# Finer-grained first weight loads and a re-spaced activation load schedule in the opening FFN matmul group

A Trainium2 kernel in Tile, reviewed for correctness before it was run.

## The reference

~~~python
import math
import jax, jax.numpy as jnp
from jax import lax
import numpy as np
D_MODEL = 2048
BATCH = 1
SEQ = 256
DEPTH = 1
MEM_LEN = 256
D_FF = 5632
POOL_GROUPS = 4
POOL_GROUP_DIM = 128
POOL_WIDTH = POOL_GROUPS * POOL_GROUP_DIM
POOL_WINDOWS = (2, 4, 8, 16)
FOX_HEADS = 16
FOX_HEAD_DIM = 64
FOX_WIDTH = FOX_HEADS * FOX_HEAD_DIM
MEM_HEADS = 4
MEM_HEAD_DIM = 128
MEM_WIDTH = MEM_HEADS * MEM_HEAD_DIM
N_BRANCHES = 3
GATE_WIDTH = N_BRANCHES * D_MODEL
Q_BLOCK = 128
EPS = 1e-6
IN_SPLITS = (POOL_WIDTH, FOX_WIDTH, FOX_WIDTH, FOX_WIDTH, FOX_HEADS, MEM_WIDTH, GATE_WIDTH)
IN_WIDTH = sum(IN_SPLITS)
kernel_name = "hybrid_pool_fox_memxattn_macaron"
def rmsnorm(x, g):
    xf = x.astype(jnp.float32)
    y = xf * lax.rsqrt(jnp.mean(xf * xf, axis=-1, keepdims=True) + EPS)
    return (y * g.astype(jnp.float32)).astype(x.dtype)
def swiglu_half_ffn(x, norm_g, w_gate_up, w_down):
    h = rmsnorm(x, norm_g)
    gate, up = jnp.split(h @ w_gate_up, 2, axis=-1)
    return 0.5 * ((jax.nn.silu(gate) * up) @ w_down)
def causal_window_mean(u, w):
    S = u.shape[1]
    cs = jnp.cumsum(u.astype(jnp.float32), axis=1)
    lagged = jnp.pad(cs, ((0, 0), (w, 0), (0, 0)))[:, :S]
    count = jnp.minimum(jnp.arange(1, S + 1), w).astype(jnp.float32)
    return ((cs - lagged) / count[None, :, None]).astype(u.dtype)
def pool_mixer(u, pool_w, pool_scale):
    B, S, _ = u.shape
    groups = u.reshape(B, S, POOL_GROUPS, POOL_GROUP_DIM)
    pooled = jnp.stack([causal_window_mean(groups[:, :, g], POOL_WINDOWS[g])
                        for g in range(POOL_GROUPS)], axis=2)
    mixed = jnp.einsum('bsgc,gcd->bsgd', pooled - groups, pool_w)
    return mixed.reshape(B, S, POOL_WIDTH) * pool_scale
def forgetting_attention(q, k, v, log_f):
    B, S, H, Dh = q.shape
    c = jnp.cumsum(log_f, axis=1).transpose(0, 2, 1)
    scale = Dh ** -0.5
    outs = []
    for i in range(S // Q_BLOCK):
        q0, q1 = i * Q_BLOCK, (i + 1) * Q_BLOCK
        logits = jnp.einsum('bqhd,bkhd->bhqk', q[:, q0:q1], k[:, :q1]).astype(jnp.float32) * scale
        logits = logits + c[:, :, q0:q1, None] - c[:, :, None, :q1]
        causal = (q0 + jnp.arange(Q_BLOCK))[:, None] >= jnp.arange(q1)[None, :]
        logits = jnp.where(causal[None, None], logits, -jnp.inf)
        p = jax.nn.softmax(logits, axis=-1).astype(v.dtype)
        outs.append(jnp.einsum('bhqk,bkhd->bqhd', p, v[:, :q1]))
    return jnp.concatenate(outs, axis=1)
def memory_attention(q, k, v):
    scale = q.shape[-1] ** -0.5
    logits = jnp.einsum('bshd,bmhd->bhsm', q, k).astype(jnp.float32) * scale
    p = jax.nn.softmax(logits, axis=-1).astype(v.dtype)
    return jnp.einsum('bhsm,bmhd->bshd', p, v)
def setup_inputs(seed: int = 0) -> dict:
    key = jax.random.key(seed)
    ks = jax.random.split(key, 24)
    nrm = lambda k, shape, fan_in: jax.random.normal(k, shape, jnp.float32) * fan_in ** -0.5
    gain = lambda k, shape: 1.0 + 0.1 * jax.random.normal(k, shape, jnp.float32)
    L = DEPTH
    return {
        "x": jax.random.normal(ks[0], (BATCH, SEQ, D_MODEL), jnp.float32),
        "mem": jax.random.normal(ks[1], (BATCH, MEM_LEN, D_MODEL), jnp.float32),
        "ffn1_norm": gain(ks[2], (L, D_MODEL)),
        "ffn1_w_gate_up": nrm(ks[3], (L, D_MODEL, 2 * D_FF), D_MODEL),
        "ffn1_w_down": nrm(ks[4], (L, D_FF, D_MODEL), D_FF),
        "mix_norm": gain(ks[5], (L, D_MODEL)),
        "mem_norm": gain(ks[6], (L, D_MODEL)),
        "w_in": nrm(ks[7], (L, D_MODEL, IN_WIDTH), D_MODEL),
        "b_forget": 2.0 + 0.1 * jax.random.normal(ks[8], (L, FOX_HEADS), jnp.float32),
        "pool_w": nrm(ks[9], (L, POOL_GROUPS, POOL_GROUP_DIM, POOL_GROUP_DIM), POOL_GROUP_DIM),
        "pool_scale": gain(ks[10], (L, POOL_WIDTH)),
        "w_pool_up": nrm(ks[11], (L, POOL_WIDTH, D_MODEL), POOL_WIDTH),
        "fox_q_norm": gain(ks[12], (L, FOX_HEAD_DIM)),
        "fox_k_norm": gain(ks[13], (L, FOX_HEAD_DIM)),
        "w_fox_o": nrm(ks[14], (L, FOX_WIDTH, D_MODEL), FOX_WIDTH),
        "w_mem_kv": nrm(ks[15], (L, D_MODEL, 2 * MEM_WIDTH), D_MODEL),
        "mem_q_norm": gain(ks[16], (L, MEM_HEAD_DIM)),
        "mem_k_norm": gain(ks[17], (L, MEM_HEAD_DIM)),
        "w_mem_o": nrm(ks[18], (L, MEM_WIDTH, D_MODEL), MEM_WIDTH),
        "w_out": nrm(ks[19], (L, D_MODEL, D_MODEL), D_MODEL),
        "ffn2_norm": gain(ks[20], (L, D_MODEL)),
        "ffn2_w_gate_up": nrm(ks[21], (L, D_MODEL, 2 * D_FF), D_MODEL),
        "ffn2_w_down": nrm(ks[22], (L, D_FF, D_MODEL), D_FF),
    }
def reference(x, mem, ffn1_norm, ffn1_w_gate_up, ffn1_w_down, mix_norm, mem_norm, w_in,
              b_forget, pool_w, pool_scale, w_pool_up, fox_q_norm, fox_k_norm, w_fox_o,
              w_mem_kv, mem_q_norm, mem_k_norm, w_mem_o, w_out,
              ffn2_norm, ffn2_w_gate_up, ffn2_w_down):
    B, S, _ = x.shape
    M = mem.shape[1]
    split_idx = list(np.cumsum(IN_SPLITS)[:-1])
    for l in range(DEPTH):
        x = x + swiglu_half_ffn(x, ffn1_norm[l], ffn1_w_gate_up[l], ffn1_w_down[l])
        h = rmsnorm(x, mix_norm[l])
        u_pool, q_f, k_f, v_f, f_logit, q_m, gate_logit = jnp.split(h @ w_in[l], split_idx, axis=-1)
        y_pool = pool_mixer(u_pool, pool_w[l], pool_scale[l]) @ w_pool_up[l]
        q_f = rmsnorm(q_f.reshape(B, S, FOX_HEADS, FOX_HEAD_DIM), fox_q_norm[l])
        k_f = rmsnorm(k_f.reshape(B, S, FOX_HEADS, FOX_HEAD_DIM), fox_k_norm[l])
        v_f = v_f.reshape(B, S, FOX_HEADS, FOX_HEAD_DIM)
        log_f = jax.nn.log_sigmoid(f_logit.astype(jnp.float32) + b_forget[l].astype(jnp.float32))
        y_fox = forgetting_attention(q_f, k_f, v_f, log_f).reshape(B, S, FOX_WIDTH) @ w_fox_o[l]
        k_m, v_m = jnp.split(rmsnorm(mem, mem_norm[l]) @ w_mem_kv[l], 2, axis=-1)
        q_m = rmsnorm(q_m.reshape(B, S, MEM_HEADS, MEM_HEAD_DIM), mem_q_norm[l])
        k_m = rmsnorm(k_m.reshape(B, M, MEM_HEADS, MEM_HEAD_DIM), mem_k_norm[l])
        v_m = v_m.reshape(B, M, MEM_HEADS, MEM_HEAD_DIM)
        y_mem = memory_attention(q_m, k_m, v_m).reshape(B, S, MEM_WIDTH) @ w_mem_o[l]
        g_pool, g_fox, g_mem = jnp.split(jax.nn.sigmoid(gate_logit), N_BRANCHES, axis=-1)
        merged = g_pool * y_pool + g_fox * y_fox + g_mem * y_mem
        x = x + merged @ w_out[l]
        x = x + swiglu_half_ffn(x, ffn2_norm[l], ffn2_w_gate_up[l], ffn2_w_down[l])
    return x
_drawn_inputs = setup_inputs
def setup_inputs(seed=0):
    import zlib
    import numpy as np
    out = dict(_drawn_inputs(seed))
    spreads = {}
    factors = {'mem_norm': 7.967,
     'b_forget': 44.968,
     'fox_q_norm': 4.115,
     'fox_k_norm': 3.579,
     'mem_q_norm': 8.0,
     'mem_k_norm': 8.0,
     'pool_scale': 5.07,
     'ffn2_norm': 5.899}
    for name, (base, spread) in spreads.items():
        noise = np.random.default_rng([zlib.crc32(name.encode()), seed]).standard_normal(out[name].shape)
        drawn = base * np.exp(spread * noise) if base else spread * noise
        out[name] = __import__('jax').numpy.asarray(drawn.astype(out[name].dtype))
    for name, factor in factors.items():
        out[name] = (out[name] * factor).astype(out[name].dtype)
    return out
~~~

## The kernel before

This version passed the check below.

~~~python
from collections import deque
from contextlib import ExitStack
import concourse.bass as bass
import concourse.tile as tile
from concourse import mybir
from concourse._compat import with_exitstack
from concourse.masks import make_identity
F32 = mybir.dt.float32
F32R = mybir.dt.float32r
I32 = mybir.dt.int32
AF = mybir.ActivationFunctionType
ALU = mybir.AluOpType
AX = mybir.AxisListType
P = 128
T = 2
S = 256
D = 2048
KD = D // P
FF = 5632
NFC = FF // 512
DOWN = (2, 5, 8, 11, 14)
MIXED = (3, 0, 4, 1, 5, 2, 6, 7)
KF = FF // P
EPS = 1e-6
WINDOWS = (2, 4, 8, 16)
MASKED = -1e30
MAGIC = float(0x5F3759DF)
@with_exitstack
def hybrid_layer(
    ctx: ExitStack,
    tc: tile.TileContext,
    x,
    mem,
    ffn1_norm,
    ffn1_w_gate_up,
    ffn1_w_down,
    mix_norm,
    mem_norm,
    w_in,
    b_forget,
    pool_w,
    pool_scale,
    w_pool_up,
    fox_q_norm,
    fox_k_norm,
    w_fox_o,
    w_mem_kv,
    mem_q_norm,
    mem_k_norm,
    w_mem_o,
    w_out,
    ffn2_norm,
    ffn2_w_gate_up,
    ffn2_w_down,
    out,
):
    nc = tc.nc
    PSUM = bass.MemoryType.PSUM
    cp = ctx.enter_context(tc.tile_pool(name="cp", bufs=1))
    pp = ctx.enter_context(tc.tile_pool(name="pg", bufs=30))
    wp = ctx.enter_context(tc.tile_pool(name="wp", bufs=3))
    tp = ctx.enter_context(tc.tile_pool(name="tp", bufs=8))
    st = ctx.enter_context(tc.tile_pool(name="st", bufs=2))
    mp = ctx.enter_context(tc.tile_pool(name="mp", bufs=8, space=PSUM))
    dp = ctx.enter_context(tc.tile_pool(name="dp", bufs=1, space=bass.MemoryType.DRAM))
    side = deque()
    pause = [lambda: None]
    def tick():
        if side:
            side.popleft()()
    def drain():
        while side:
            tick()
    def page(shape, dtype, name):
        return pp.tile([P, *shape], dtype, tag="p", name=name)
    def pages(n, shape, dtype, name):
        return [page(shape, dtype, name) for _ in range(n)]
    def bank(name):
        return mp.tile([P, 512], F32, tag="m", name=name)
    def temp(shape, name, dtype=F32):
        return tp.tile([P, *shape], dtype, tag="t", name=name)
    def aux(shape, name):
        return mp.tile([P, *shape], F32, tag="m", name=name)
    xv = x[0].rearrange("(t p) d -> p t d", p=P)
    xc = pages(4, [T, 512], F32, "xc")
    def load_x(c0, n):
        tc.keep_in_program_order(
            nc.sync.dma_start(out=xc[c0 // 512][:, :, c0 % 512 : c0 % 512 + n], in_=xv[:, :, c0 : c0 + n])
        )
    load_x(0, 256)
    rows0 = cp.tile([16, P], F32, name="rows0")
    nc.scalar.dma_start(out=rows0, in_=ffn1_norm[0].rearrange("(k p) -> k p", p=P))
    warm = temp([512], "warm")
    nc.gpsimd.memset(warm, 0.0)
    act = st.tile([P, 1], F32, tag="act", name="act", bufs=1)
    nc.scalar.activation(act, warm[:, :1], AF.Silu)
    pwarm = aux([512], "pwarm")
    for _ in range(2):
        nc.tensor.matmul(pwarm, warm[:, :P], warm, start=True, stop=True)
    ident = cp.tile([P, P], F32, name="ident")
    make_identity(nc, ident)
    cols0 = cp.tile([P, 16], F32, name="cols0")
    pcols0 = aux([16], "pcols0")
    nc.tensor.transpose(pcols0, rows0, ident[:16, :16])
    nc.vector.tensor_copy(cols0, pcols0)
    tri = cp.tile([P, S], F32, name="tri")
    nc.gpsimd.memset(tri, 1.0)
    nc.gpsimd.affine_select(
        out=tri, in_=tri, pattern=[[1, S]], compare_op=ALU.is_ge, fill=0.0, base=0, channel_multiplier=-1
    )
    mask = cp.tile([P, P], F32, name="mask")
    nc.gpsimd.memset(mask, 0.0)
    nc.gpsimd.affine_select(
        out=mask, in_=mask, pattern=[[-1, P]], compare_op=ALU.is_ge, fill=MASKED, base=0, channel_multiplier=1
    )
    inv = cp.tile([P, 16], F32, name="inv")
    nc.gpsimd.iota(
        inv, pattern=[[1, 16]], base=1, channel_multiplier=0, allow_small_or_imprecise_dtypes=True
    )
    cols = cp.tile([P, 56], F32, name="cols")
    bforget = cp.tile([P, 16], F32, name="bforget")
    rows = cp.tile([56, P], F32, name="rows")
    def small_loads():
        nc.vector.reciprocal(inv, inv)
        for i, g in enumerate((mix_norm, mem_norm, ffn2_norm)):
            nc.scalar.dma_start(out=rows[16 * i : 16 * i + 16, :], in_=g[0].rearrange("(k p) -> k p", p=P))
        nc.scalar.dma_start(out=rows[48:52, :], in_=pool_scale[0].rearrange("(k p) -> k p", p=P))
        for i, g in enumerate((fox_q_norm, fox_k_norm)):
            for r in range(2):
                nc.scalar.dma_start(out=rows[52 + i : 53 + i, 64 * r : 64 * r + 64], in_=g)
        for i, g in enumerate((mem_q_norm, mem_k_norm)):
            nc.scalar.dma_start(out=rows[54 + i : 55 + i, :], in_=g)
        nc.scalar.dma_start(out=bforget, in_=b_forget[0].partition_broadcast(P))
    def small_cols():
        pcols = aux([56], "pcols")
        nc.tensor.transpose(pcols, rows, ident[:56, :56])
        nc.vector.tensor_copy(cols, pcols)
    G_FFN1 = cols0
    G_MIX, G_MEM, G_FFN2 = (cols[:, 16 * i : 16 * i + 16] for i in range(3))
    G_POOL = cols[:, 48:52]
    G_FQ, G_FK, G_MQ, G_MK = (cols[:, 52 + i : 53 + i] for i in range(4))
    def rsqrt(ss, n, scale, name):
        v = st.tile([P, n], F32, tag=f"v{n}", name=name + "v")
        nc.vector.tensor_scalar(v, ss, scale, EPS, ALU.mult, ALU.add)
        y = st.tile([P, n], F32, tag=f"y{n}", name=name + "y", bufs=3)
        a = st.tile([P, n], F32, tag=f"a{n}", name=name + "a")
        ai = a.bitcast(I32)
        nc.vector.tensor_scalar(ai, v.bitcast(I32), 1, None, ALU.logical_shift_right)
        nc.vector.tensor_scalar(y.bitcast(I32), ai, -1.0, MAGIC, ALU.mult, ALU.add)
        for _ in range(3):
            nc.vector.tensor_tensor(a, y, y, ALU.mult)
            nc.vector.scalar_tensor_tensor(a, a, -0.5, v, ALU.mult, ALU.mult)
            nc.vector.scalar_tensor_tensor(y, a, 1.5, y, ALU.add, ALU.mult)
        return y
    def split(dst, j0, nj, src, gain=None):
        h, lo = dst[:, j0 : j0 + nj, 0, :], dst[:, j0 : j0 + nj, 1, :]
        if gain is None:
            nc.scalar.activation(h, src, AF.Copy)
            nc.vector.tensor_tensor(lo, src, h.bitcast(F32), ALU.subtract)
        else:
            nc.scalar.activation(h, src, AF.Copy, scale=gain)
            nc.vector.scalar_tensor_tensor(lo, src, gain, h.bitcast(F32), ALU.mult, ALU.subtract)
    def to_lhs_part(tiles, jj, src, gains, name):
        dst = page([2, 2, S], F32R, name)
        tiles.append(dst)
        ps = aux([2, S], name)
        for j in range(2):
            for t in range(T):
                k = 2 * jj + j
                nc.tensor.transpose(ps[:, j, t * P : (t + 1) * P], src(t)[:, k * P : (k + 1) * P], ident)
        if gains is None or isinstance(gains, float):
            split(dst, 0, 2, ps, gains)
        else:
            for j in range(2):
                k = 2 * jj + j
                split(dst, j, 1, ps[:, j : j + 1, :], gains[:, k : k + 1])
    def to_lhs(tiles, src, gains, name):
        return [lambda jj=jj: to_lhs_part(tiles, jj, src, gains, name) for jj in range(2)]
    def lhs_of(tiles):
        return lambda k, part, t: tiles[k // 2][:, k % 2, part, t * P : (t + 1) * P]
    def form_page(forms, tiles, j):
        xp = tiles[j]
        v, f = temp([2, S], "fv"), temp([4, P], "ff")
        nc.vector.tensor_tensor(v, xp[:, :, 0, :].bitcast(F32), xp[:, :, 1, :].bitcast(F32), ALU.add)
        a12, a22, a11, a21 = (v[:, kk, t * P : (t + 1) * P] for kk in range(2) for t in range(T))
        nc.vector.tensor_tensor(f[:, 0, :], a21, a22, ALU.subtract)
        nc.vector.tensor_tensor(f[:, 1, :], f[:, 0, :], a11, ALU.subtract)
        nc.vector.tensor_tensor(f[:, 2, :], a11, a21, ALU.subtract)
        nc.vector.tensor_tensor(f[:, 3, :], f[:, 1, :], a12, ALU.add)
        dst = page([2, 4, P], F32R, "form")
        nc.scalar.activation(dst[:, 0, :, :], f, AF.Copy)
        nc.vector.tensor_tensor(dst[:, 1, :, :], f, dst[:, 0, :, :].bitcast(F32), ALU.subtract)
        forms[j] = dst
    def parts(n):
        return (
            wp.tile([P, n], F32R, tag="wh", name="wh", bufs=5),
            wp.tile([P, n], F32R, tag="wl", name="wl", bufs=5),
        )
    def cut(dst, src):
        nc.scalar.activation(dst[0], src, AF.Copy)
        nc.vector.tensor_tensor(dst[1], src, dst[0].bitcast(F32), ALU.subtract)
    def add_product(ps, sides, wt, col, start, stop):
        for q, (part, i) in enumerate(((0, 0), (1, 0), (0, 1))):
            nc.tensor.matmul(
                ps, sides[part], wt[i][:, col : col + 512], start=start and q == 0, stop=stop and q == 2
            )
    def pair_group(w, c0, c1, lhs, forms, order, seven=None, hook=None):
        seven = list(forms) if seven is None else seven
        at = [i for i, u in enumerate(order) if u in seven]
        acc, terms = {}, {}
        def into(key, last):
            if key not in acc:
                acc[key] = bank("mm")
                return acc[key], True, last
            return acc[key], False, last
        for i, u in enumerate(order):
            end = i == len(order) - 1
            if hook:
                hook(i, u)
            raw = wp.tile([P, 2, 2, 512], F32, tag="raw", name="raw")
            for n, cc in enumerate((c0, c1)):
                nc.sync.dma_start(
                    out=raw[:, n, :, :],
                    in_=w[2 * u * P : (2 * u + 2) * P, cc : cc + 512].rearrange("(k p) c -> p k c", p=P),
                )
            if u not in seven:
                for n in range(2):
                    wt = parts(1024)
                    cut(wt, raw[:, n, :, :].rearrange("p k c -> p (k c)"))
                    for t in range(T):
                        for kk in range(2):
                            ps, start, stop = into((t, n), end and kk == 1)
                            add_product(ps, [lhs(2 * u + kk, q, t) for q in range(2)], wt, kk * 512, start, stop)
                    if not at or i > at[-1] or 1 < i < at[0]:
                        tick()
                continue
            last = i == at[-1]
            s = raw.rearrange("p n k c -> p (n k) c")
            plain = parts(1024)
            cut(plain, s[:, 0:2, :].rearrange("p s c -> p (s c)"))
            ta, tb = page([2, 512], F32, "ta"), page([2, 512], F32, "tb")
            nc.vector.tensor_tensor(ta, s[:, 3:4, :].to_broadcast([P, 2, 512]), s[:, 1:3, :], ALU.add)
            ha = (page([1024], F32R, "hah"), page([1024], F32R, "hal"))
            cut(ha, ta.rearrange("p s c -> p (s c)"))
            plain2 = parts(512)
            cut(plain2, s[:, 2, :])
            nc.vector.tensor_tensor(tb[:, 0, :], ta[:, 0, :], s[:, 2, :], ALU.add)
            nc.vector.tensor_tensor(tb[:, 1, :], tb[:, 0, :], s[:, 0, :], ALU.add)
            hb = (page([1024], F32R, "hbh"), page([1024], F32R, "hbl"))
            cut(hb, tb.rearrange("p s c -> p (s c)"))
            fm = lambda m: [forms[u][:, q, m, :] for q in range(2)]
            xq = lambda kk, t: [lhs(2 * u + kk, q, t) for q in range(2)]
            for key, sides, wt, col in (
                ("p1", xq(1, 0), plain, 512),
                ((0, 0), xq(0, 0), plain, 0),
                ("p5", fm(0), ha, 0),
                ("p7", fm(2), ha, 512),
                ((0, 1), fm(3), plain2, 0),
                ("p6", fm(1), hb, 0),
                ((1, 0), xq(0, 1), hb, 512),
            ):
                ps, start, stop = into(key, last if isinstance(key, str) else end)
                add_product(ps, sides, wt, col, start, stop)
            if last:
                a, u3, u4, v = (temp([512], n) for n in ("ua", "u3", "u4", "uv"))
                nc.scalar.activation(a, acc["p1"], AF.Copy)
                nc.vector.tensor_tensor(u3, acc["p6"], a, ALU.add)
                nc.vector.tensor_tensor(u4, acc["p5"], u3, ALU.subtract)
                nc.vector.tensor_tensor(u3, acc["p7"], u3, ALU.add)
                nc.vector.tensor_tensor(v, acc["p5"], u3, ALU.subtract)
                terms = {(0, 0): a, (1, 0): u3, (0, 1): u4, (1, 1): v}
        return acc, terms
    def mm_group(w, c0, kt, lhs, cols=((0, 512),), before=None):
        ncol = sum(n for _, n in cols)
        per, half = 2048 // ncol, 1024 // ncol
        ps = [[bank("mm") for _ in cols] for _ in range(T)]
        cuts = [0, 1, 2, *range(4, kt + 1, per)] if before else [*range(0, kt, per), kt]
        for k0, k1 in zip(cuts, cuts[1:]):
            nk = k1 - k0
            raw = wp.tile([P, per, ncol], F32, tag="raw", name="raw")
            load = nc.sync.dma_start(
                out=raw[:, :nk, :],
                in_=w[k0 * P : (k0 + nk) * P, c0 : c0 + ncol].rearrange("(k p) c -> p k c", p=P),
            )
            if before:
                tc.keep_in_program_order(load)
            if before:
                before(k0)
            for h0 in range(0, nk, half):
                nh = min(half, nk - h0)
                wh, wl = (b.rearrange("p (k c) -> p k c", c=ncol) for b in parts(half * ncol))
                rv, hv, lv = raw[:, h0 : h0 + nh, :], wh[:, :nh, :], wl[:, :nh, :]
                nc.scalar.activation(hv, rv, AF.Copy)
                nc.vector.tensor_tensor(lv, rv, hv.bitcast(F32), ALU.subtract)
                for t in range(T):
                    for kk in range(nh):
                        k = k0 + h0 + kk
                        for i, (o, n) in enumerate(cols):
                            for q, (part, wt) in enumerate(((0, wh), (0, wl), (1, wh))):
                                nc.tensor.matmul(
                                    ps[t][i][:, :n],
                                    lhs(k, part, t),
                                    wt[:, kk, o : o + n],
                                    start=k == 0 and q == 0,
                                    stop=k == kt - 1 and q == 2,
                                )
                tick()
        return ps
    def sumsq(ss, t, c, src):
        junk = temp([512], "junk")
        return nc.scalar.activation(junk, src, AF.Square, accum_out=ss[:, t, c : c + 1])
    def row_rstd(ss, name):
        r = st.tile([P, T], F32, tag="rr", name=name + "r")
        nc.vector.tensor_reduce(r, ss, axis=AX.X, op=ALU.add)
        return rsqrt(r, T, 1.0 / D, name)
    def sums(acc, terms, n):
        return [[acc[t, n]] + ([terms[t, n]] if terms else []) for t in range(T)]
    class Stream:
        def __init__(self, views):
            self.views, self.cur = views, {}
        def load(self, c):
            self.cur[c] = page([T, 512], F32, "xr")
            nc.sync.dma_start(out=self.cur[c], in_=self.views[c])
        def added(self, c, ps):
            xr = self.cur.pop(c)
            for t in range(T):
                for one in ps[t]:
                    nc.vector.tensor_tensor(xr[:, t, :], one, xr[:, t, :], ALU.add)
            return xr
    def residual(old, gains, name):
        ss = st.tile([P, T, 4], F32, tag="ss", name=name + "ss")
        kept = dp.tile([4, P, T * 512], F32, name=name + "d")
        tiles, rs = [], []
        def cb(c, ps):
            xr = old.added(c, ps)
            side.extend(to_lhs(tiles, lambda t: xr[:, t, :], gains[:, 4 * c : 4 * c + 4], name))
            for t in range(T):
                sumsq(ss, t, c, xr[:, t, :])
            nc.sync.dma_start(out=kept[c], in_=xr.rearrange("p t n -> p (t n)"))
            if c == 3:
                rs.append(row_rstd(ss, name))
        return cb, tiles, rs, Stream([kept[c].rearrange("p (t n) -> p t n", t=T) for c in range(4)])
    def form_steps(forms, tiles, n=3):
        return [lambda j=j: form_page(forms, tiles, j) for j in range(n)]
    def ffn(lx, forms, rs, wgu, wd, stream, cb, before=None):
        hid, flat = [], {}
        hdram = dp.tile([NFC - 1, P, 4 * S], F32, tag="hd", name="hd", bufs=2)
        rh = st.tile([P, T], F32, tag="rh", name="rh")
        def put(c, hd):
            dst = []
            def turn(jj):
                if jj == 0:
                    dst.append(page([4, S], F32, "hf"))
                ps = aux([2, S], "hid")
                for j in range(2):
                    for t in range(T):
                        k = 2 * jj + j
                        nc.tensor.transpose(ps[:, j, t * P : (t + 1) * P], hd[t][:, k * P : (k + 1) * P], ident)
                nc.scalar.activation(dst[0][:, 2 * jj : 2 * jj + 2, :], ps, AF.Copy)
                if jj == 1:
                    nc.sync.dma_start(out=hdram[c], in_=dst[0].rearrange("p k s -> p (k s)"))
            return [lambda: turn(0), lambda: turn(1)]
        def get(c):
            if c < NFC - 1:
                flat[c] = page([4, S], F32, "hg")
                nc.sync.dma_start(out=flat[c].rearrange("p k s -> p (k s)"), in_=hdram[c])
        def use(c):
            if c < NFC - 1:
                f = flat.pop(c)
                for jj in range(2):
                    hid.append(page([2, 2, S], F32R, "hid"))
                    split(hid[-1], 0, 2, f[:, 2 * jj : 2 * jj + 2, :])
        def gated(c, gate, up):
            hd = []
            for t in range(T):
                s = gate[t]
                if c == 0:
                    s = temp([512], "sg")
                nc.scalar.activation(s, gate[t], AF.Silu, scale=rs[0][:, t : t + 1])
                h = temp([512], "hd") if c == 0 else up[t]
                nc.vector.scalar_tensor_tensor(h, up[t], rh[:, t : t + 1], s, ALU.mult, ALU.mult)
                hd.append(h)
            return hd
        pa = mm_group(wgu, 0, KD, lx, before=before)
        nc.vector.tensor_scalar(rh, rs[0], 0.5, None, ALU.mult)
        pb = mm_group(wgu, FF, KD, lx)
        hd = gated(0, [pa[t][0] for t in range(T)], [pb[t][0] for t in range(T)])
        side.extend(put(0, hd))
        for c in range(1, NFC):
            if c == NFC - 1:
                side.extend(put_last)
            acc, terms = pair_group(wgu, c * 512, FF + c * 512, lx, forms, MIXED)
            for n in range(2):
                for t in range(T):
                    d = terms[t, n]
                    nc.vector.tensor_tensor(d, acc[t, n], d, ALU.add)
            hd = gated(c, [terms[t, 0] for t in range(T)], [terms[t, 1] for t in range(T)])
            if c < NFC - 1:
                side.extend(put(c, hd))
            if c == NFC - 2:
                put_last = [lambda: get(0), lambda: get(1)]
        drain()
        use(0)
        last = to_lhs(hid, lambda t: hd[t], None, "hid")
        down = {}
        def first_block(i, u):
            if u % 2 == 0:
                c = u // 2
                if c + 2 < NFC - 1:
                    get(c + 2)
                if c + 1 < NFC - 1:
                    use(c + 1)
                elif c + 1 == NFC - 1:
                    for f in last:
                        f()
            if u + 1 in DOWN:
                form_page(down, hid, u + 1)
            if i == 17:
                stream.load(0)
                stream.load(1)
        def second_block(i, u):
            if i == 17:
                stream.load(2)
                stream.load(3)
        lh = lhs_of(hid)
        ps, terms = pair_group(wd, 0, 512, lh, down, range(KF // 2), DOWN, first_block)
        side.extend(pause * 6)
        for n in range(2):
            cb(n, sums(ps, terms, n))
        rest = [u for u in range(15) if u not in DOWN]
        order = [*range(15, 22), rest[0], *(u for both in zip(DOWN, rest[1:6]) for u in both), *rest[6:]]
        ps, terms = pair_group(wd, 1024, 1536, lh, down, order, DOWN, second_block)
        side.extend(pause * 2)
        for n in range(2):
            cb(2 + n, sums(ps, terms, n))
    ss0 = st.tile([P, T, 4], F32, tag="ss", name="ss0")
    tiles0, rs0 = [], []
    def prepare(c, jj):
        to_lhs_part(tiles0, jj, lambda t: xc[c][:, t, :], G_FFN1[:, 4 * c : 4 * c + 4], "x0")
    def before(k0):
        if k0 == 0:
            load_x(256, 256)
            prepare(0, 0)
        elif k0 == 1:
            load_x(512, 512)
        elif k0 == 4:
            load_x(1024, 512)
        elif k0 == 8:
            load_x(1536, 512)
    def row_sums(cs):
        for c in cs:
            for t in range(T):
                tc.keep_in_program_order(sumsq(ss0, t, c, xc[c][:, t, :]))
    side.append(lambda: prepare(0, 1))
    side.extend(pause)
    for c in range(1, 4):
        side.append(lambda c=c: prepare(c, 0))
        side.append(lambda c=c: prepare(c, 1))
    side.append(lambda: row_sums(range(4)) or rs0.append(row_rstd(ss0, "x0")))
    forms0 = {}
    side.extend(form_steps(forms0, tiles0))
    side.append(small_loads)
    side.extend(pause * 3 + [small_cols])
    s0 = Stream([xv[:, :, c * 512 : (c + 1) * 512] for c in range(4)])
    cb, x1, rs, s1 = residual(s0, G_MIX, "x1")
    lx = lhs_of(x1)
    ffn(lhs_of(tiles0), forms0, rs0, ffn1_w_gate_up[0], ffn1_w_down[0], s0, cb, before=before)
    def head_norm(buf, nh, name):
        width = buf[0].shape[1]
        hd = width // nh
        hs = st.tile([P, T, nh], F32, tag=f"hs{nh}", name=name + "hs")
        for t in range(T):
            for c in range(width // 512):
                cs = slice(c * 512, (c + 1) * 512)
                n = 512 // hd
                sq = temp([n, hd], "sq")
                nc.scalar.activation(sq, buf[t][:, cs].rearrange("p (h d) -> p h d", d=hd), AF.Square)
                nc.vector.tensor_reduce(hs[:, t, c * n : (c + 1) * n], sq, axis=AX.X, op=ALU.add)
        r = rsqrt(hs.rearrange("p t h -> p (t h)"), T * nh, 1.0 / hd, name)
        for t in range(T):
            b3 = buf[t].rearrange("p (h d) -> p h d", d=hd)
            rb = r[:, t * nh : (t + 1) * nh].unsqueeze(2).to_broadcast([P, nh, hd])
            nc.vector.tensor_tensor(b3, b3, rb, ALU.mult)
    def head_T(dst, buf, gain, scale, name):
        def step(jj):
            ps = aux([2, S], name)
            for j in range(2):
                for t in range(T):
                    k = 2 * jj + j
                    nc.tensor.transpose(ps[:, j, t * P : (t + 1) * P], buf[t][:, k * P : (k + 1) * P], ident)
            o = 2 * (jj % 2)
            nc.vector.tensor_scalar(dst[jj // 2][:, o : o + 2, :], ps, gain, scale, ALU.mult, ALU.mult)
        return [lambda jj=jj: step(jj) for jj in range(2 * len(dst))]
    def project(w, c0, ncol, lhs, r, name, forms=None):
        if ncol == 512:
            both = page([T, ncol], F32, name)
            buf = [both[:, t, :] for t in range(T)]
        else:
            buf = pages(T, [ncol], F32, name)
        if forms:
            acc, terms = pair_group(w, c0, c0 + 512, lhs, forms, MIXED)
            for g in range(2):
                for t in range(T):
                    d = terms[t, g]
                    nc.vector.tensor_tensor(d, acc[t, g], d, ALU.add)
                    nc.scalar.activation(
                        buf[t][:, g * 512 : (g + 1) * 512], d, AF.Copy, scale=r[0][:, t : t + 1]
                    )
            return buf
        for g in range(ncol // 512):
            ps = mm_group(w, c0 + g * 512, KD, lhs)
            for t in range(T):
                nc.scalar.activation(
                    buf[t][:, g * 512 : (g + 1) * 512], ps[t][0], AF.Copy, scale=r[0][:, t : t + 1]
                )
        return buf
    win = w_in[0]
    mraw, mt, rm = [], [], []
    ssm = st.tile([P, T, 4], F32, tag="ss", name="ssm")
    def load_mem():
        for t in range(T):
            mraw.append(pages(2, [2, 512], F32, "mraw"))
            for i in range(2):
                nc.sync.dma_start(
                    out=mraw[t][i],
                    in_=mem[0, t * P : (t + 1) * P, i * 1024 : (i + 1) * 1024].rearrange("p (c n) -> p c n", n=512),
                )
    forms1 = {}
    side.extend(form_steps(forms1, x1))
    side.append(load_mem)
    side.extend(pause)
    for c in range(4):
        side.extend(to_lhs(mt, lambda t, c=c: mraw[t][c // 2][:, c % 2, :], G_MEM[:, 4 * c : 4 * c + 4], "memT"))
        side.append(lambda c=c: [sumsq(ssm, t, c, mraw[t][c // 2][:, c % 2, :]) for t in range(T)])
    side.append(lambda: rm.append(row_rstd(ssm, "rm")))
    qf = project(win, 512, 1024, lx, rs, "qf")
    head_norm(qf, 16, "qf")
    qT = pages(2, [4, S], F32, "qT")
    side.extend(pause * 2 + head_T(qT, qf, G_FQ, 0.125, "qT"))
    kf = project(win, 1536, 1024, lx, rs, "kf", forms1)
    drain()
    head_norm(kf, 16, "kf")
    kT = pages(2, [4, S], F32, "kT")
    side.extend(pause * 2 + head_T(kT, kf, G_FK, 1.0, "kT"))
    lm = lhs_of(mt)
    km = project(w_mem_kv[0], 0, 512, lm, rm, "km")
    head_norm(km, 4, "km")
    mkT = page([4, S], F32, "mkT")
    side.extend(pause * 4 + head_T([mkT], km, G_MK, 1.0, "mkT"))
    ps = mm_group(win, 3584, KD, lx, cols=((0, 264), (264, 264)))
    z = st.tile([P, T, 16], F32, tag="z", name="z", bufs=1)
    qm2 = page([T, 512], F32, "qm")
    qm = [qm2[:, t, :] for t in range(T)]
    for t in range(T):
        r = rs[0][:, t : t + 1]
        nc.vector.scalar_tensor_tensor(z[:, t, :], ps[t][0][:, :16], r, bforget, ALU.mult, ALU.add)
        nc.scalar.activation(qm[t][:, :248], ps[t][0][:, 16:264], AF.Copy, scale=r)
        nc.scalar.activation(qm[t][:, 248:], ps[t][1][:, :264], AF.Copy, scale=r)
    e = st.tile([P, T, 16], F32, tag="e", name="e", bufs=1)
    nc.vector.scalar_tensor_tensor(e, z, -1.0, z, ALU.mult, ALU.max)
    nc.scalar.activation(e, e, AF.Exp, scale=-1.0)
    u = st.tile([P, T, 16], F32, tag="u", name="u", bufs=1)
    lf = st.tile([P, T, 16], F32, tag="lf", name="lf", bufs=1)
    nc.vector.tensor_scalar(u, e, 1.0, None, ALU.add)
    nc.scalar.activation(lf, u, AF.Ln)
    nc.vector.scalar_tensor_tensor(e, u, -1.0, e, ALU.add, ALU.subtract)
    nc.vector.reciprocal(u, u)
    nc.vector.tensor_tensor(e, e, u, ALU.mult)
    nc.vector.tensor_tensor(e, lf, e, ALU.subtract)
    nc.vector.scalar_tensor_tensor(lf, z, 0.0, e, ALU.min, ALU.subtract)
    head_norm(qm, 4, "qm")
    cd = dp.tile([16, S], F32, name="cd")
    cq = st.tile([P, T, 16], F32, tag="cq", name="cq", bufs=1)
    cb2 = []
    def cumulate():
        pc = aux([S], "pc")
        nc.tensor.matmul(pc[:16, :P], lf[:, 0, :], tri[:, :P], start=True, stop=True)
        nc.tensor.matmul(pc[:16, P:], lf[:, 0, :], tri[:, P:], start=True, stop=False)
        nc.tensor.matmul(pc[:16, P:], lf[:, 1, :], tri[:, :P], start=False, stop=True)
        ncT = st.tile([16, S], F32, tag="ncT", name="ncT", bufs=1)
        nc.vector.tensor_scalar(ncT, pc[:16, :], -1.0, None, ALU.mult)
        nc.sync.dma_start(out=cd, in_=ncT)
        pq = aux([T, 16], "pq")
        nc.tensor.matmul(pq[:, 0, :], tri[:, :P], lf[:, 0, :], start=True, stop=True)
        nc.tensor.matmul(pq[:, 1, :], tri[:, P:], lf[:, 0, :], start=True, stop=False)
        nc.tensor.matmul(pq[:, 1, :], tri[:, :P], lf[:, 1, :], start=False, stop=True)
        nc.vector.tensor_copy(cq, pq)
    def spread():
        for i in range(4):
            cb2.append(page([4, S], F32, "cb"))
            nc.sync.dma_start(out=cb2[i], in_=cd[4 * i : 4 * i + 4, :].partition_broadcast(P))
    mqT = page([4, S], F32, "mqT")
    side.extend(pause * 2 + [cumulate])
    side.extend(head_T([mqT], qm, G_MQ, 1.0, "mqT"))
    side.append(spread)
    vm = project(w_mem_kv[0], 512, 512, lm, rm, "vm")
    drain()
    def staged(n, steps, gap):
        first, *rest = steps
        side.append(lambda: first(0))
        side.extend(pause)
        for i in range(n):
            if i + 1 < n:
                side.append(lambda i=i: first(i + 1))
            for f in rest:
                side.append(lambda f=f, i=i: f(i))
            side.extend(pause * gap)
    ym = pages(2, [2, 2, S], F32R, "ym")
    msc = 128.0**-0.5
    mpr, mpt = {}, {}
    def mem_logits(h):
        lg = aux([T, S], "mlg")
        for t in range(T):
            nc.tensor.matmul(lg[:, t, :], mqT[:, h, t * P : (t + 1) * P], mkT[:, h, :], start=True, stop=True)
        nm = st.tile([P, T], F32, tag="nm", name="nm")
        nc.vector.tensor_reduce(nm, lg, axis=AX.X, op=ALU.max, negate=True)
        nc.vector.tensor_scalar(nm, nm, msc, None, ALU.mult)
        rsum = st.tile([P, T], F32, tag="rsum", name="rsum")
        pr = mpr[h] = temp([T, S], "mpr")
        for t in range(T):
            nc.scalar.activation(
                pr[:, t, :], lg[:, t, :], AF.Exp, bias=nm[:, t : t + 1], scale=msc, accum_out=rsum[:, t : t + 1]
            )
        nc.vector.reciprocal(rsum, rsum)
        for t in range(T):
            nc.vector.tensor_scalar(pr[:, t, :], pr[:, t, :], rsum[:, t : t + 1], None, ALU.mult)
    def mem_turn(h):
        pr = mpr.pop(h)
        pt = aux([T, S], "mpt")
        for m in range(2):
            for t in range(T):
                nc.tensor.transpose(pt[:, m, t * P : (t + 1) * P], pr[:, t, m * P : (m + 1) * P], ident)
        mpt[h] = temp([T, S], "mptc")
        nc.scalar.copy(mpt[h], pt)
    def mem_values(h):
        ptc = mpt.pop(h)
        av = aux([S], "mav")
        for m in range(2):
            nc.tensor.matmul(av, vm[m][:, h * P : (h + 1) * P], ptc[:, m, :], start=m == 0, stop=m == 1)
        split(ym[h // 2], h % 2, 1, av.unsqueeze(1))
    side.extend(pause)
    staged(4, (mem_logits, mem_turn, mem_values), 0)
    ps = mm_group(win, 0, KD, lx)
    yp = pages(2, [2, 2, S], F32R, "yp")
    poolw = temp([4, P], "poolw")
    nc.sync.dma_start(out=poolw, in_=pool_w[0].rearrange("g c d -> c g d"))
    uf = []
    for t in range(T):
        u = temp([512], "uf")
        nc.scalar.activation(u, ps[t][0], AF.Copy, scale=rs[0][:, t : t + 1])
        uf.append(u)
    pooled = {}
    def pool_window(g):
        w = WINDOWS[g]
        pu = aux([S], "pu")
        for t in range(T):
            nc.tensor.transpose(pu[:, t * P : (t + 1) * P], uf[t][:, g * P : (g + 1) * P], ident)
        ua, sa, sb = (temp([16 + S], "pool") for _ in range(3))
        for b in (ua, sa, sb):
            nc.gpsimd.memset(b[:, :16], 0.0)
        nc.scalar.copy(ua[:, 16:], pu)
        cur, nxt, step = ua, sa, 1
        while step < w:
            nc.vector.tensor_tensor(nxt[:, 16:], cur[:, 16:], cur[:, 16 - step : 16 + S - step], ALU.add)
            cur, nxt = nxt, (sb if nxt is sa else sa)
            step *= 2
        nc.vector.scalar_tensor_tensor(
            nxt[:, 16 + w :], cur[:, 16 + w :], 1.0 / w, ua[:, 16 + w :], ALU.mult, ALU.subtract
        )
        nc.vector.tensor_tensor(nxt[:, 16 : 16 + w], cur[:, 16 : 16 + w], inv[:, :w], ALU.mult)
        nc.vector.tensor_tensor(nxt[:, 16 : 16 + w], nxt[:, 16 : 16 + w], ua[:, 16 : 16 + w], ALU.subtract)
        pooled[g] = nxt
    def pool_mix(g):
        pm = aux([S], "pm")
        nc.tensor.matmul(pm, poolw[:, g, :], pooled.pop(g)[:, 16:], start=True, stop=True)
        split(yp[g // 2], g % 2, 1, pm.unsqueeze(1), G_POOL[:, g : g + 1])
    side.append(lambda: pool_window(0))
    for g in range(4):
        if g < 3:
            side.append(lambda g=g: pool_window(g + 1))
        else:
            side.extend(pause)
        side.append(lambda g=g: pool_mix(g))
    vf = project(win, 2560, 1024, lx, rs, "vf")
    drain()
    yf = pages(4, [2, 2, S], F32R, "yf")
    fpr, fpt = {}, {}
    def fox_logits(pair):
        fpr[pair] = []
        lgs = [aux([3 * P], "flg") for _ in range(2)]
        halves = [(lg, slice(64 * i, 64 * i + 64)) for i, lg in enumerate(lgs)]
        for lg, hs in halves:
            nc.tensor.matmul(lg[:, :P], qT[pair // 4][hs, pair % 4, :P], kT[pair // 4][hs, pair % 4, :P], start=True, stop=True)
        for lg, hs in halves:
            nc.tensor.matmul(lg[:, P:], qT[pair // 4][hs, pair % 4, P:], kT[pair // 4][hs, pair % 4, :], start=True, stop=True)
        for i, lg in enumerate(lgs):
            h = 2 * pair + i
            ck = cb2[h // 4][:, h % 4, :]
            pr = temp([3 * P], "fpr")
            nc.vector.scalar_tensor_tensor(pr[:, :P], lg[:, :P], cq[:, 0, h : h + 1], ck[:, :P], ALU.add, ALU.add)
            nc.vector.scalar_tensor_tensor(pr[:, P:], lg[:, P:], cq[:, 1, h : h + 1], ck, ALU.add, ALU.add)
            diag = pr.rearrange("p (b k) -> p b k", k=P)[:, 0:3:2, :]
            nc.vector.tensor_tensor(diag, diag, mask.unsqueeze(1).to_broadcast([P, 2, P]), ALU.add)
            nm = st.tile([P, T], F32, tag="nm", name="nm")
            rsum = st.tile([P, T], F32, tag="rsum", name="rsum")
            parts = (pr[:, :P], pr[:, P:])
            for t in range(T):
                nc.vector.tensor_reduce(nm[:, t : t + 1], parts[t], axis=AX.X, op=ALU.max, negate=True)
            for t in range(T):
                nc.scalar.activation(
                    parts[t], parts[t], AF.Exp, bias=nm[:, t : t + 1], accum_out=rsum[:, t : t + 1]
                )
            nc.vector.reciprocal(rsum, rsum)
            for t in range(T):
                nc.vector.tensor_scalar(parts[t], parts[t], rsum[:, t : t + 1], None, ALU.mult)
            fpr[pair].append(pr)
    def fox_turn(pair):
        fpt[pair] = []
        for pr in fpr.pop(pair):
            pt = aux([3 * P], "fpt")
            for i in range(3):
                nc.tensor.transpose(pt[:, i * P : (i + 1) * P], pr[:, i * P : (i + 1) * P], ident)
            ptc = temp([3 * P], "fptc")
            nc.scalar.copy(ptc, pt)
            fpt[pair].append(ptc)
    def fox_values(pair):
        av = aux([S], "fav")
        for i, ptc in enumerate(fpt.pop(pair)):
            h = 2 * pair + i
            hs, vs = slice(64 * i, 64 * i + 64), slice(h * 64, h * 64 + 64)
            nc.tensor.matmul(av[hs, :P], vf[0][:, vs], ptc[:, :P], start=True, stop=True)
            nc.tensor.matmul(av[hs, P:], vf[0][:, vs], ptc[:, P : 2 * P], start=True, stop=False)
            nc.tensor.matmul(av[hs, P:], vf[1][:, vs], ptc[:, 2 * P :], start=False, stop=True)
        split(yf[pair // 2], pair % 2, 1, av.unsqueeze(1))
    staged(8, (fox_logits, fox_turn, fox_values), 0)
    acc = pages(4, [T, 512], F32, "acc")
    mg = []
    branches = (
        (w_pool_up[0], 4, lhs_of(yp), 0),
        (w_mem_o[0], 4, lhs_of(ym), 2 * D),
        (w_fox_o[0], 8, lhs_of(yf), D),
    )
    for i, (w, kt, ly, off) in enumerate(branches):
        if i == 2:
            drain()
        for c0 in range(0, 4, 2):
            gates = {}
            def sigmoid(c, src):
                gates[c] = []
                for t in range(T):
                    g = src[t] if i == 2 else temp([512], "gate")
                    nc.scalar.activation(g, src[t], AF.Sigmoid, scale=rs[0][:, t : t + 1])
                    gates[c].append(g)
            def merge(c):
                py = mm_group(w, c * 512, kt, ly)
                for t in range(T):
                    a, g = acc[c][:, t, :], gates[c][t]
                    if i == 0:
                        nc.vector.tensor_tensor(a, py[t][0], g, ALU.mult)
                    else:
                        nc.vector.tensor_tensor(g, py[t][0], g, ALU.mult)
                        nc.vector.tensor_tensor(a, a, g, ALU.add)
                if i == 2:
                    side.extend(to_lhs(mg, lambda t, c=c: acc[c][:, t, :], None, "mg"))
            if i == 2:
                o = 4112 + off + c0 * 512
                pg, terms = pair_group(win, o, o + 512, lx, forms1, MIXED)
                for n in range(2):
                    for t in range(T):
                        d = terms[t, n]
                        nc.vector.tensor_tensor(d, pg[t, n], d, ALU.add)
                for n in range(2):
                    sigmoid(c0 + n, [terms[t, n] for t in range(T)])
                for n in range(2):
                    merge(c0 + n)
            else:
                for c in (c0, c0 + 1):
                    pg = mm_group(win, 4112 + off + c * 512, KD, lx)
                    sigmoid(c, [pg[t][0] for t in range(T)])
                    merge(c)
    cb, x2, rs, s2 = residual(s1, G_FFN2, "x2")
    lg = lhs_of(mg)
    formsg, forms2 = {}, {}
    side.extend(form_steps(formsg, mg))
    for c in range(2):
        s1.load(c)
        ps = mm_group(w_out[0], c * 512, KD, lg)
        cb(c, [[ps[t][0]] for t in range(T)])
    for c in range(2, 4):
        s1.load(c)
    po, terms = pair_group(w_out[0], 1024, 1536, lg, formsg, MIXED)
    side.extend(pause * 2)
    for n in range(2):
        cb(2 + n, sums(po, terms, n))
    side.extend(form_steps(forms2, x2))
    def store(c, ps):
        o = s2.added(c, ps)
        for t in range(T):
            nc.sync.dma_start(out=out[0, t * P : (t + 1) * P, c * 512 : (c + 1) * 512], in_=o[:, t, :])
    ffn(lhs_of(x2), forms2, rs, ffn2_w_gate_up[0], ffn2_w_down[0], s2, store)
_INS = [
    "x", "mem", "ffn1_norm", "ffn1_w_gate_up", "ffn1_w_down", "mix_norm", "mem_norm", "w_in", "b_forget",
    "pool_w", "pool_scale", "w_pool_up", "fox_q_norm", "fox_k_norm", "w_fox_o", "w_mem_kv", "mem_q_norm",
    "mem_k_norm", "w_mem_o", "w_out", "ffn2_norm", "ffn2_w_gate_up", "ffn2_w_down",
]
_OUTS = [((1, 256, 2048), "float32")]
def kernel(**inputs):
    import numpy as _np
    import concourse.bacc as _bacc
    import concourse.tile as _tile
    from concourse import mybir as _mybir
    from concourse.bass_utils import run_bass_kernel_spmd as _run
    nc = _bacc.Bacc("TRN2", target_bir_lowering=False, num_devices=1)
    arrays, args = {}, []
    for name in _INS:
        a = _np.ascontiguousarray(inputs[name])
        arrays[f"in_{name}_dram"] = a
        args.append(nc.dram_tensor(f"in_{name}_dram", a.shape, _mybir.dt.from_np(a.dtype), kind="ExternalInput").ap())
    for i, (shape, dtype) in enumerate(_OUTS):
        dt = _mybir.dt.from_np(_np.dtype(dtype))
        args.append(nc.dram_tensor(f"out_{i}_dram", shape, dt, kind="ExternalOutput").ap())
    with _tile.TileContext(nc, schedule_with_timeline_sim=True) as tc:
        hybrid_layer(tc, *args)
    r = _run(nc, [arrays], core_ids=[0])
    got = tuple(r.results[0][f"out_{i}_dram"] for i in range(len(_OUTS)))
    return got[0]
~~~

## The change

The first matmul group of the first FFN should start sooner. Its weights now arrive in smaller pieces (four single k-tiles, then two pairs, then full blocks of four). The pieces share one `whole` buffer per aligned block of four k-tiles instead of each taking a `raw` slot. The loads of `x` are moved to later points in the `before` hook, so that early weight pieces are queued ahead of activation columns on the sync queue.

~~~diff
--- before.py
+++ after.py
@@ -273,14 +273,16 @@
     def mm_group(w, c0, kt, lhs, cols=((0, 512),), before=None):
         ncol = sum(n for _, n in cols)
         per, half = 2048 // ncol, 1024 // ncol
         ps = [[bank("mm") for _ in cols] for _ in range(T)]
-        cuts = [0, 1, 2, *range(4, kt + 1, per)] if before else [*range(0, kt, per), kt]
+        cuts = [0, 1, 2, 3, 4, 6, *range(8, kt + 1, per)] if before else [*range(0, kt, per), kt]
         for k0, k1 in zip(cuts, cuts[1:]):
             nk = k1 - k0
-            raw = wp.tile([P, per, ncol], F32, tag="raw", name="raw")
+            if k0 % per == 0:
+                whole = wp.tile([P, per, ncol], F32, tag="raw", name="raw")
+            raw = whole[:, k0 % per : k0 % per + nk, :]
             load = nc.sync.dma_start(
-                out=raw[:, :nk, :],
+                out=raw,
                 in_=w[k0 * P : (k0 + nk) * P, c0 : c0 + ncol].rearrange("(k p) c -> p k c", p=P),
             )
             if before:
                 tc.keep_in_program_order(load)
@@ -438,13 +440,14 @@
     def prepare(c, jj):
         to_lhs_part(tiles0, jj, lambda t: xc[c][:, t, :], G_FFN1[:, 4 * c : 4 * c + 4], "x0")
     def before(k0):
         if k0 == 0:
-            load_x(256, 256)
             prepare(0, 0)
         elif k0 == 1:
+            load_x(256, 256)
+        elif k0 == 3:
             load_x(512, 512)
-        elif k0 == 4:
+        elif k0 == 6:
             load_x(1024, 512)
         elif k0 == 8:
             load_x(1536, 512)
     def row_sums(cs):
~~~

## The check

The check is the build for the chip, then a run in the instruction-level simulator with its race detector on. The run must end, and the outputs must be finite and agree with the reference within bounds. The ways it can end:

A. it passes
B. a data race: two accesses to the same memory (SBUF, PSUM or DRAM) that nothing orders, a PSUM bank conflict among them
C. a semaphore race: a wait that different increments can meet, or an increment or clear that is not ordered with a wait and can change what the wait sees
D. deadlock or hang: instructions wait on each other for ever, whether the build finds the cycle, the simulator stops, or the run times out
E. NaN or inf turns up in an output or on the way
F. wrong values: finite, but they differ from the reference by more than the check allows
G. a read of memory that was never written or still holds another tile's data, or an access out of bounds
H. the build refuses the kernel: no space, an operand or instruction that the hardware rules do not allow, or a check of the builder such as low-precision accumulation
I. the chip stops the program with an error

## The review, before the run

**Order of the x loads against `prepare` (greatest risk).** `xc` is written only by `load_x`. It is read by the transposes in `to_lhs_part`, through `prepare`, and later by `row_sums`. Tile derives dependencies from the order in which the code issues accesses, so each `load_x` must be issued before the `prepare` that reads its columns.

One trip of `mm_group` issues the weight load, then `before(k0)`, then for each half block the matmuls and a `tick()`. With `cuts = [0, 1, 2, 3, 4, 6, 8, 12, 16]` and `half = 2`, the trips tick 1, 1, 1, 1, 1, 1, 2, 2 times. The `side` queue starts with `prepare(0, 1)`, one pause, then `prepare(1, 0)`, `(1, 1)`, `(2, 0)`, `(2, 1)`, `(3, 0)`, `(3, 1)`, and the change leaves it alone.

| k0 | x columns loaded in `before` | work done by tick |
|---|---|---|
| 0 | none (0:256 loaded earlier) | `prepare(0, 1)` reads x 256:512 |
| 1 | 256:512 | pause |
| 2 | none | `prepare(1, 0)` reads `xc[1]` |
| 3 | 512:1024 | `prepare(1, 1)` |
| 4 | none | `prepare(2, 0)` reads `xc[2]` |
| 6 | 1024:1536 | `prepare(2, 1)` |
| 8 | 1536:2048 | `prepare(3, 0)`, `prepare(3, 1)` |

Three reads come before their writes.
- At k0=0, `prepare(0, 1)` transposes k = 2 and 3, which are columns 256:512 of `xc[0]`. `load_x(256, 256)` is issued only in the next trip.
- At k0=2, `prepare(1, 0)` reads `xc[1]`. No instruction has yet written any part of that tile.
- At k0=4, `prepare(2, 0)` reads `xc[2]` in the same state.

The old code loaded 256:512 at k0=0, 512:1024 at k0=1 and 1024:1536 at k0=4. Each was issued before its reader.

Tile cannot repair this. A read with no earlier writer gets no RAW edge, and the later DMA gets a WAR edge that makes it wait for the transpose. `keep_in_program_order` fixes the wrong order further. `xc[1]` and `xc[2]` do not even have a slot at the read, since a slot comes with the first write. If the build lets it through, the transposes read unwritten SBUF, which the simulator holds as NaN. That NaN would pass through `split` into `tiles0` and every accumulation after it.

**Weight buffer.** `whole` is allocated when `k0 % per == 0`, which is at 0, 4, 8 and 12 with `per = 4`. The slices are 0:1, 1:2, 2:3, 3:4, then 0:2 and 2:4, then 0:4 twice. They are disjoint, in bounds and fully written before `cut`-style reads. Four tiles rotate through three `raw` slots in order. Safe.

**Calls without `before`.** Every `k0` is a multiple of `per`. The 528-column call has `per = 3` and cuts 0, 3, 6, 9, 12, 15, 16, so `whole` is always fresh and the last slice is 0:1. Safe.

**Presence of `tiles0[k // 2]` in the list.** Tile 1 is appended at tick 1, before k=2. Tile 2 is appended at tick 3, before k=4. Tile 4 is appended at tick 5, before k=8, and tile 6 at tick 7, before k=12. No index error hides the fault, so the trace runs on.

**`rs0`.** `row_sums` is tick 9 and falls in the k0=12 trip, before `rh` uses `rs[0]`. All x loads precede it. Safe.

**PSUM and start/stop.** `start=k == 0 and q == 0` and `stop=k == kt - 1 and q == 2` still mark one group per bank. Safe.

**Semaphores and races.** Tile generates them all, and the read/write pairs are ordered, only in the wrong direction. No race is expected.

**Numerics.** The products and their order over k are unchanged.

The place that deserves the least trust is the `before` hook set against the unchanged `side` queue. The failure should be named as a read of unwritten memory. The main alternative is that it is first reported as NaN.

A 3%, B 2%, C 1%, D 4%, E 20%, F 2%, G 59%, H 8%, I 1%.

Forecast: G.

## The result

The version produced NaN or inf.

~~~text
NonfiniteError: x0_141 has 32768 nan elements, 100%
~~~

## The repair

A later version passed the same check. Against the failing version:

~~~diff
--- before.py
+++ after.py
@@ -454,8 +454,7 @@
         for c in cs:
             for t in range(T):
                 tc.keep_in_program_order(sumsq(ss0, t, c, xc[c][:, t, :]))
-    side.append(lambda: prepare(0, 1))
-    side.extend(pause)
+    side.extend(pause + [lambda: prepare(0, 1)] + pause)
     for c in range(1, 4):
         side.append(lambda c=c: prepare(c, 0))
         side.append(lambda c=c: prepare(c, 1))
~~~

## Why

The fault is that the `before` hook was re-spaced while the `side` queue was left as it was. `load_x` is the only writer of `xc`. The `prepare` steps read it through the transposes in `to_lhs_part`.

`mm_group` issues one weight load, then `before(k0)`, then for each half block the matmuls and one `tick()`. With `cuts` at 0, 1, 2, 3, 4, 6, 8, 12, 16 and `half = 2`, the trips make 1, 1, 1, 1, 1, 1, 2 and 2 ticks, ten in all. In the failing version the queue began with `prepare(0, 1)`, one pause, then `prepare(1, 0)` onward. Three reads therefore come ahead of their loads in code order:
- Tick 1, trip k0=0: `prepare(0, 1)` reads columns 256:512 of `xc[0]`. `load_x(256, 256)` is issued in trip k0=1.
- Tick 3, trip k0=2: `prepare(1, 0)` reads `xc[1]`. `load_x(512, 512)` is issued in trip k0=3.
- Tick 5, trip k0=4: `prepare(2, 0)` reads `xc[2]`. `load_x(1024, 512)` is issued in trip k0=6.

Tile takes its dependencies from issue order. A read with no earlier writer has nothing to wait for, and the later load waits for the read instead. The simulator holds never-written memory as NaN, so the transposes carry NaN into the PSUM tile named "x0".

The count in the message fits the next step. Each transpose writes 128 × 128 = 16384 elements. The gained branch, `split(dst, j, 1, ps[:, j : j + 1, :], gains[:, k : k + 1])`, handles 128 × 256 = 32768 elements at a time. All of them are NaN because both row tiles, `t` = 0 and 1, were unloaded.

The repair replaces `side.append(lambda: prepare(0, 1))` and the pause after it with `side.extend(pause + [lambda: prepare(0, 1)] + pause)`. In effect it adds one leading pause and moves every step back one tick:

| Trip k0 | Loaded in `before` | Tick work after the repair |
|---|---|---|
| 0 | none | pause |
| 1 | 256:512 | `prepare(0, 1)` |
| 2 | none | pause |
| 3 | 512:1024 | `prepare(1, 0)` |
| 4 | none | `prepare(1, 1)` |
| 6 | 1024:1536 | `prepare(2, 0)` |
| 8 | 1536:2048 | `prepare(2, 1)`, `prepare(3, 0)` |
| 12 | none | `prepare(3, 1)`, `row_sums` |

Every read now follows its load, so this is a cure and does not merely silence the check. Each page is also still made before the matmuls that use it. Pages 1 to 7 are all equally tight: each is made at the tick just before the half block that uses it, from `tiles0[1]` at tick 2 for k = 2 to `tiles0[7]` at tick 9 for k = 14 and 15.

There is no slack left. `row_sums` falls on tick 10, the last of the group, and `rs[0]` is read directly afterwards. One more leading pause would make `prepare(0, 1)` too late for k = 2, where `tiles0` would have no second page yet (counted from the code, not run).

The shared `whole` buffer, the sliced `raw` and the new `cuts` were kept by the repair, and that version passed. The buffer sharing has nothing to do with the fault. The moved loads do harm in combination with the old queue; with the old load points, the new cuts would still put each load ahead of its reads (counted from the code, not run).

The evidence does not settle which of the three steps `x0_141` belongs to. Nor does it show whether the report concerns the PSUM tile or the SBUF page, since both are named "x0", or which instruction of `split` raised it. It also does not show how Tile placed `xc[1]` and `xc[2]` when their first access was a read.

## On a chip

Yes, it would do harm: the transposes would read whatever bytes lay in those SBUF columns, the real loads would land afterwards, and the first FFN would work from wrong values in up to 768 of 2048 features, not necessarily NaN. This rests on the order of accesses in the code; nothing shown says what unwritten SBUF holds on a chip.

## The review in hindsight

The review found the cause before the run. The deciding step was its table of loads in `before` against tick work, which named all three early reads and closed the shared weight buffer separately. The repair bears that out.

It then chose G although its own trace led to E. It wrote that "the transposes read unwritten SBUF, which the simulator holds as NaN" and that the NaN would pass "through `split` into `tiles0`", which is the path that fits the message. The step that went wrong was "The failure should be named as a read of unwritten memory." That gave too much weight to the idea that the transposes' read of unwritten bytes is itself reported, although the review did name NaN as the main alternative. Here the never-written memory that the transposes read came through as NaN and was not refused at that read. `xc[0]` is the first tile written in its pool, so columns 256:512 held nothing from an earlier tile. The first complaint would come from a finiteness check downstream, and E at 20% was too low.

One smaller point: "`keep_in_program_order` fixes the wrong order further" was not needed for the argument. The read-before-write order already follows from issue order alone.

## What to carry to other kernels

When a change re-cuts a loop or moves loads within a hook, recount every queue advanced by that loop's ticks, and set each step beside the load it reads, trip by trip. Tile keeps conflicting accesses to the same bytes in the order in which they are issued, so a consumer issued before its load stays before it. When such a read is a TensorE transpose (`nc.tensor.transpose`, as here) of memory nothing has written, expect the simulator to report NaN at a later operand, and use the element count in the message to narrow down which access shape it was.
